# A change to a kernel

A Trainium2 kernel in raw Bass. Each change is traced through the code before it is run; then its result is given, and at the end why.

## The inputs

From the reference program:

~~~python
D_MODEL = 1024
BATCH = 1
SEQ = 256
DEPTH = 2
DEC_BATCH = 8
DEC_SEQ = 16
PAST_LEN = 256
CHUNK = 64
MIX_WIDTH = D_MODEL
CONV_CH = 512
CONV_K = 31
POOL_CH = MIX_WIDTH - CONV_CH
POOL_WINDOWS = (2, 4, 8, 16)
POOL_GROUPS = 4
POOL_GC = POOL_CH // POOL_GROUPS
POOL_HIST = 15
D_FF = 2816
N_EXPERTS = 8
TOP_K = 2
EXPERT_FF = 2816
N_DENSE = (DEPTH + 1) // 2
N_MOE = DEPTH // 2
EPS = 1e-6
kernel_name = 'hybrid_conv_pool_stream_step'
_drawn_inputs = setup_inputs
def setup_inputs(seed: int = 0) -> dict:
    key = jax.random.key(seed)
    ks = jax.random.split(key, 24)
    f32 = jnp.float32
    def nrm(k, shape, s):
        return s * jax.random.normal(k, shape, f32)
    return {
        'x_prompt': nrm(ks[0], (BATCH, SEQ, D_MODEL), 1.0),
        'x_sample': nrm(ks[1], (DEC_BATCH, DEC_SEQ, D_MODEL), 1.0),
        'state_conv': nrm(ks[2], (DEPTH, DEC_BATCH, CONV_K - 1, CONV_CH), 0.5),
        'state_pool': nrm(ks[3], (DEPTH, DEC_BATCH, POOL_HIST, POOL_CH), 1.0),
        'norm_mix': 1.0 + nrm(ks[4], (DEPTH, D_MODEL), 0.05),
        'w_in': nrm(ks[5], (DEPTH, D_MODEL, 2 * CONV_CH + POOL_CH), D_MODEL ** -0.5),
        'conv_w': nrm(ks[6], (DEPTH, CONV_K, CONV_CH), CONV_K ** -0.5),
        'conv_b': nrm(ks[7], (DEPTH, CONV_CH), 0.02),
        'conv_ln_g': 1.0 + nrm(ks[8], (DEPTH, CONV_CH), 0.05),
        'conv_ln_b': nrm(ks[9], (DEPTH, CONV_CH), 0.02),
        'pool_w': nrm(ks[10], (DEPTH, POOL_GROUPS, POOL_GC, POOL_GC), POOL_GC ** -0.5),
        'pool_scale': 1.0 + nrm(ks[11], (DEPTH, POOL_CH), 0.1),
        'w_out': nrm(ks[12], (DEPTH, MIX_WIDTH, D_MODEL), MIX_WIDTH ** -0.5),
        'norm_ffn': 1.0 + nrm(ks[13], (DEPTH, D_MODEL), 0.05),
        'dense_w_gate': nrm(ks[14], (N_DENSE, D_MODEL, D_FF), D_MODEL ** -0.5),
        'dense_w_up': nrm(ks[15], (N_DENSE, D_MODEL, D_FF), D_MODEL ** -0.5),
        'dense_w_down': nrm(ks[16], (N_DENSE, D_FF, D_MODEL), D_FF ** -0.5),
        'router_w': nrm(ks[17], (N_MOE, D_MODEL, N_EXPERTS), D_MODEL ** -0.5),
        'router_b': nrm(ks[18], (N_MOE, N_EXPERTS), 0.01),
        'moe_w_gate': nrm(ks[19], (N_MOE, N_EXPERTS, D_MODEL, EXPERT_FF), D_MODEL ** -0.5),
        'moe_w_up': nrm(ks[20], (N_MOE, N_EXPERTS, D_MODEL, EXPERT_FF), D_MODEL ** -0.5),
        'moe_w_down': nrm(ks[21], (N_MOE, N_EXPERTS, EXPERT_FF, D_MODEL), EXPERT_FF ** -0.5),
        'norm_final': 1.0 + nrm(ks[22], (D_MODEL,), 0.05),
    }
def setup_inputs(seed=0):
    import zlib
    import numpy as np
    out = dict(_drawn_inputs(seed))
    spreads = {}
    factors = {}
    for name, (base, spread) in spreads.items():
        noise = np.random.default_rng([zlib.crc32(name.encode()), seed]).standard_normal(out[name].shape)
        drawn = base * np.exp(spread * noise) if base else spread * noise
        out[name] = __import__('jax').numpy.asarray(drawn.astype(out[name].dtype))
    for name, factor in factors.items():
        out[name] = (out[name] * factor).astype(out[name].dtype)
    return out
~~~

## The kernel

This version passes the check below. Parts that the changes do not touch are left out, as marked.

~~~python
from contextlib import ExitStack
import numpy as np
import concourse.bass as bass
from concourse import mybir
F32 = mybir.dt.float32
F32R = mybir.dt.float32r
I32 = mybir.dt.int32
U32 = mybir.dt.uint32
ALU = mybir.AluOpType
ACT = mybir.ActivationFunctionType
AXX = mybir.AxisListType.X
P = 128
D = 1024
KD = D // P
SEQ = 256
NSEQ, DSEQ = 8, 16
TOK = SEQ + NSEQ * DSEQ
NTB = TOK // P
CH = 512
NCB = CH // P
TAPS = 31
CHIST = TAPS - 1
# ... lines 23 to 28 left out
LAYERS = 2
TILE = 2048
CSEG = CHIST + DSEQ
CEXT = CHIST + SEQ + NSEQ * CSEG
PSEG = PHIST + DSEQ
PEXT = PHIST + SEQ + NSEQ * PSEG
# ... lines 35 to 44 stand in the diff
NST, NPST = len(STATES), 3
ST_BANK = [5, 2, 5, 6, 7, 0, 1]
PST_BUF = [0, 1, 1]
Z_BANK = [6, 7, 0, 1]
# ... lines 49 to 56 stand in the diff
def state_stores(i):
# ... lines 58 to 64 stand in the diff
GEN_WOUT = [[1] * 4, [8, 8, 9, 8]]
GEN_DENSE = [2, 2, 1, 1, 2, 2]
DENSE_UNITS = NF * NTB
# ... lines 68 to 83 left out
LAST = NE - 1
# ... lines 85 to 88 left out
def build(nc, a):
    ctx = ExitStack()
    with ctx:
        base = 16512
        at = {}
        def place(name, floats, dt=F32, offset=None, parts=P):
            o = at["next"] if offset is None else offset
            t = nc.alloc_sbuf_tensor_at(name, [parts, floats], dt, offset=base + o)
            if offset is None:
                at["next"] = (o + floats * 4 + 31) // 32 * 32
            at[name] = o
            return t
# ... lines 101 to 103 left out
        raw = place("raw", 6 * TILE)
# ... lines 105 to 110 left out
        ext = place("ext", e_floats)
        ident = place("ident", P)
# ... lines 113 to 119 left out
        s0 = (at["next"] + 31) // 32 * 32
        hist = place("hist", 3 * CH, offset=s0)
        pool_w = place("pool_w", NCB * P, offset=s0)
        sgm = place("sgm", WIN, offset=s0 + 2048)
        win_a = place("win_a", 271, offset=s0 + 3584)
# ... lines 125 to 130 stand in the diff
        ft_hi = place("ft_hi", 2 * FT, F32R, offset=at["ext"] + D * 4)
        ft_lo = place("ft_lo", 2 * FT, F32R, offset=at["ext"] + D * 4 + 2048)
        silu = place("silu", FT, offset=s0 + 4096)
        act_b = place("act_b", FT, offset=s0 + 5120)
        assert base + s0 + 6144 <= 229344
        oh, ol = at["a_hi"], at["a_lo"]
        xt = place("xt", KD * TOK, offset=oh)
        xT_hi = [place(f"xT_hi{i}", D, F32R, offset=oh + 4096 * i) for i in range(2)]
        xT_lo = [place(f"xT_lo{i}", D, F32R, offset=ol + 4096 * i) for i in range(2)]
        ye_hi = [place(f"ye_hi{i}", 512, F32R, offset=oh + at_) for i, at_ in enumerate((10240, 2048))]
        ye_lo = [place(f"ye_lo{i}", 512, F32R, offset=ol + at_) for i, at_ in enumerate((10240, 2048))]
# ... lines 142 to 179 left out
        xbuf = ext[:, 0:D]
        ybuf = ext[:, D:2 * D]
        back = [ext[:, 2 * D:3 * D], xbuf]
        x_rows = nc.dram_tensor("x_rows", (NE * NTB * P, D), F32, kind="Internal").ap()
        y_rows = nc.dram_tensor("y_rows", (NE * P, D), F32, kind="Internal").ap()
        ps = ctx.enter_context(nc.psum_tensor("ps", [P, 8, 512], F32))
        def cext(c):
            return ext[:, c * CEXT:(c + 1) * CEXT]
        def pext(g):
            o = NCB * CEXT + g * PEXT
            return ext[:, o:o + PEXT]
        def c_sample(c, off, n):
            return cext(c)[:, CHIST + SEQ:].rearrange("p (s t) -> p s t", t=CSEG)[:, :, off:off + n]
        def p_sample(g, off, n):
# ... lines 194 to 210 stand in the diff
            pooled, _, n = STATES[i]
            rows, seg = (PHIST, PSEG) if pooled else (CHIST, CSEG)
            return rows + seg * max(n - 1, 0)
        def state_cols(i, c):
            pooled, s, n = STATES[i]
            e = pext(c) if pooled else cext(c)
            hist_n, seg = (PHIST, PSEG) if pooled else (CHIST, CSEG)
            o = SEQ if n == 0 else hist_n + SEQ + s * seg + DSEQ
            return e[:, o:o + state_rows(i)]
        S = {n: sem(n) for n in (
            "x_loaded0 x_loaded1 x_loaded2 const_loaded prm_loaded_sp prm_loaded_act prm_loaded_pool "
            "prm_turned prm_ready mean_w_ready mhalf_ready ident_loaded gain_loaded "
            "first_loaded first_hi first_lo down_half "
            "ssq_done ms_ready rstd_ready gbc_loaded h_ready ht_done hT_hi hT_lo "
            "blk_done sig_done gated p_done "
            "hist_loaded hist_turned hist_ready ext_zeroed "
# ... lines 227 to 242 left out
        lo_ready = [sem(f"lo_ready{i}") for i in range(6)]
        def slot(t, i):
            return t[:, i * TILE:(i + 1) * TILE]
        def load(sp, s, uses, src, rows):
            if not isinstance(uses, int) or uses > 0:
                sp.wait_ge(lo_ready[s], uses)
            sp.dma_start(slot(raw, s).rearrange("p (k n) -> p k n", k=rows), src).then_inc(loaded[s], 16)
        def make_hi(act, s, uses):
            act.wait_ge(loaded[s], uses * 16 + 16)
            act.activation(slot(w_hi, s), slot(raw, s), ACT.Copy).then_inc(hi_ready[s], 1)
        def make_lo(dve, s, uses):
            dve.wait_ge(hi_ready[s], uses + 1)
            dve.tensor_tensor(slot(w_lo, s), slot(raw, s), slot(w_hi, s).bitcast(F32), ALU.subtract)\
               .then_inc(lo_ready[s], 1)
        def ht_bank(tb, half):
            return OUT_BANK[tb] + half
        def ht_view(t, tb, half):
            four = t[:, half * 4 * TOK:(half + 1) * 4 * TOK].rearrange("p (k t) -> p k t", t=TOK)
# ... lines 261 to 271 left out
        class Dense:
# ... lines 273 to 275 left out
            def at(self, k):
# ... lines 277 to 292 left out
        class Item:
# ... lines 294 to 298 left out
            def at(self, c, kind):
# ... lines 300 to 342 left out
        def sp_expert_tile(sp, it, c, kind):
            k, i = it.at(c, kind), int(kind[1])
            s = MOE_SLOT[k % 6]
            sp.wait_ge(lo_ready[s], it.uses(k))
            if kind[0] == "x":
                both = slot(raw, s).rearrange("p (k m n) -> p k m n", k=4, m=2)
                sp.dma_start(both[:, :, 0], of_expert(gate_rows, it.e, i)[:, :, 5 * 512:]).then_inc(loaded[s], 16)
                sp.dma_start(both[:, :, 1], of_expert(up_rows, it.e, i)[:, :, 5 * 512:]).then_inc(loaded[s], 16)
# ... lines 351 to 387 left out
        def mixture(eng, item, before=None, after=None):
# ... lines 389 to 415 left out
        def _(sp):
            def store(l, i):
                pooled, s0_, n = STATES[i]
                sp.wait_ge(S["st_copied"], NST * l + i + 1)
                rows, seg = (PHIST, PSEG) if pooled else (CHIST, CSEG)
                kind = "pool" if pooled else "conv"
                dst = a[f"new_{kind}_sample"][l] if n else a[f"new_{kind}_prompt"][l]
                b = PST_BUF[i] if pooled else i - NPST
                src = stage_p[b] if pooled else stage_c[:, b * CH:(b + 1) * CH]
                done = f"stp_stored{b}" if pooled else "stc_stored"
                for j in range(max(n, 1)):
                    sp.dma_start(dst[s0_ + j], src[j * seg:j * seg + rows, :]).then_inc(S[done], 16)
            xp = a["x_prompt"][0].rearrange("(t p) d -> t p d", p=P)
            rows = [xp[0], xp[1], a["x_sample"].rearrange("s t d -> (s t) d")]
            for tb in TB_ORDER:
                sp.dma_start(x[:, tb * D:(tb + 1) * D], rows[tb]).then_inc(S[f"x_loaded{tb}"], 16)
                if tb == TB_ORDER[1]:
# ... lines 433 to 439 stand in the diff
                              .then_inc(loaded[0] if m else S["first_loaded"], 16)
                        for n in range(LAYERS):
                            sp.dma_start(prm_rows[0:TAPS * NCB, (1 + n) * P:(2 + n) * P],
# ... lines 443 to 445 left out
                    load(sp, s, GEN_WIN[l][s], w[:, :, t * 256:(t + 1) * 256], KD)
                w = a["w_out"][l].rearrange("(t k p) n -> t p k n", p=P, k=2)
                for s, t in enumerate(WOUT_TILES):
                    load(sp, WOUT_SLOT[s], GEN_WOUT[l][s], w[t], 2)
                for i in range(NST):
                    store(l, i)
                sp.wait_ge(S["stc_stored"], 16 * CST_STORES * (l + 1))
                if l == 0:
                    for kind in "gu":
                        sp_tile(sp, dense, kind, 0, 0)
# ... lines 456 to 461 stand in the diff
                if it.done is None:
                    return
                sp.wait_ge(S["y_stored"], 16 * 2 * NTB)
                sp.wait_ge(S["x_turned"], 2 * it.n)
                sp.dma_start(xbuf, x_rows.rearrange("(b p) d -> b p d", p=P)[bass.ds(NTB * it.e + it.blk, 1)]
                             .rearrange("o p d -> (o p) d")).then_inc(S["x_again"], 16)
                for c, kind in MOE_ORDER:
                    sp_expert_tile(sp, it, c, kind)
            for e, c, kind in list(MOE_MAIN)[2:]:
                sp_expert_tile(sp, MAIN[e], c, kind)
            mixture(sp, item)
# ... lines 473 to 521 left out
        def expert_hi(act, it, k):
# ... lines 523 to 525 left out
            act.wait_ge(loaded[s], 16 * it.loads(k) + (32 if k in (TWICE_MAIN if it.done is None else TWICE_PAIR) else 16))
            act.activation(slot(w_hi, s), slot(raw, s), ACT.Copy).then_inc(hi_ready[s], 1)
        def expert_silu(act, it, c):
            act.wait_ge(S["tile_used"], it.used(it.at(c, "g1" if c < 5 else "x1")))
# ... lines 530 to 542 left out
        def expert_y(act, it):
            act.wait_ge(S["tile_used"], it.used(it.at(5, "d0")))
            if it.n:
                act.wait_ge(S["y_kept"], 16 * it.n)
            for i in range(2):
                act.activation(ybuf[:, i * 512:(i + 1) * 512], ps[:, i, :], ACT.Copy).then_inc(S["y_taken"], 1)
        def expert_ye(act, it):
            for i in range(2):
                if i == 0:
                    act.wait_ge(S["ye_half"], it.n - LAST + 1)
                else:
                    act.wait_ge(S["tile_used"], it.used(it.at(5, "d0")))
                act.activation(ye_hi[i][:, :], ps[:, i, :], ACT.Copy).then_inc(S["ye_hi_ready"], 1)
        @block.scalar
        def _(act):
            act.dma_start(ident[:, :], a["c_ident"]).then_inc(S["ident_loaded"], 16)
# ... lines 559 to 561 left out
            for l in range(LAYERS):
# ... lines 563 to 566 left out
                def first_hi(m):
                    act.wait_ge(loaded[0] if m else S["first_loaded"], 16)
                    act.activation(block_of(w_hi, 0, m), block_of(raw, 0, m), ACT.Copy)\
# ... lines 570 to 576 left out
                    first_hi(1)
                if l == 0:
                    make_hi(act, 1, GEN_WIN[l][1])
# ... lines 580 to 603 stand in the diff
                    stored = l * pst_stores(b) + sum(state_stores(n) for n in range(i) if PST_BUF[n] == b)
                    if stored:
                        act.wait_ge(S[f"stp_stored{b}"], 16 * stored)
                    act.activation(stage_p[b][0:state_rows(i), :], ps[0:state_rows(i), ST_BANK[i], 0:CH], ACT.Copy)\
                       .then_inc(S["st_copied"], 1)
                def diagonals(i, first, end):
                    c = 2 + i
                    for j in range(first, end):
                        col = C_CW + (l * TAPS + j) * NCB + c
                        act.activation(diag[i][:, j * P:(j + 1) * P], ident[:, :], ACT.Copy,
                                       scale=prm[:, col:col + 1]).then_inc(S["diag_ready"], 1)
                for s in range(2):
                    make_hi(act, WOUT_SLOT[s], GEN_WOUT[l][s])
                act.wait_ge(S["ext_zeroed"], 2 * l + 2)
                for g in range(NCB):
                    bank = WIN_BANK[P_BLK[g]]
                    act.wait_ge(S["blk_done"], 12 * l + P_BLK[g] + 1)
                    act.activation(pext(g)[:, PHIST:PHIST + SEQ], ps[:, bank, 0:SEQ], ACT.Copy)\
                       .then_inc(S["p_done"], 1)
                    act.activation(p_sample(g, PHIST, DSEQ), streams(ps[:, bank, SEQ:TOK]), ACT.Copy)\
# ... lines 624 to 635 left out
                def bias(c):
                    return prm[:, C_CB + 4 * l + c:C_CB + 4 * l + c + 1]
                def normalize(i):
                    tb = TB_ORDER[i]
                    act.wait_ge(S["shift_ready"], NTB * l + i + 1)
                    act.activation(y_all(i), ln_psum(i), ACT.Identity, scale=ln_rstd[:, tb:tb + 1],
                                   bias=ln_shift[:, tb:tb + 1]).then_inc(S["yn_ready"], 1)
                def gain_silu(i):
                    act.wait_ge(S["yn_turned"], NTB * l + i + 1)
                    for c in range(NCB):
                        ins = act.activation(y_sb(i, c), ps[:, LN_BANK[i], c * P:(c + 1) * P], ACT.Silu,
                                             scale=prm[:, C_LG + 4 * l + c:C_LG + 4 * l + c + 1],
                                             bias=prm[:, C_LB + 4 * l + c:C_LB + 4 * l + c + 1])
                    ins.then_inc(S["c_done"], 1)
                    act.wait_ge(S["c_done"], NTB * l + i + 1)
                    act.activation(ht_view(a_hi, TB_ORDER[i], 0), y_all(i), ACT.Copy).then_inc(S["c_hi"], 1)
                act.wait_ge(lo_ready[2], GEN_WIN[l][2] + 1)
                for i in range(NPST, NST):
                    rows, b = state_rows(i), i - NPST
                    act.wait_ge(S["st_turned"], NST * l + i + 1)
                    act.activation(stage_c[0:rows, b * CH:(b + 1) * CH], ps[0:rows, ST_BANK[i], 0:CH], ACT.Copy)\
# ... lines 657 to 666 stand in the diff
                    if g == 3:
                        normalize(0)
                    act.activation(a_hi[:, (4 + g) * TOK:(5 + g) * TOK], ps[:, Z_BANK[g], 0:TOK], ACT.Copy,
                                   scale=prm[:, C_PS + 4 * l + g:C_PS + 4 * l + g + 1]).then_inc(S["z_hi"], 1)
                gain_silu(0)
                for i in range(2):
                    if l == 0:
# ... lines 674 to 689 stand in the diff
                normalize(2)
                gain_silu(1)
                gain_silu(2)
# ... lines 693 to 713 left out
            act.wait_ge(S["y_blk"], NTB * LAYERS)
# ... lines 715 to 718 left out
            def item(it):
# ... lines 720 to 727 left out
                for c in range(NX):
# ... lines 729 to 749 left out
                    if c == 1 and it.done is None and it.n == 0:
                        act.wait_ge(S["lg_ready"], 1)
                        for tb in range(NTB):
                            act.activation(gate[:, tb * NE:(tb + 1) * NE], lg[:, tb * NE:(tb + 1) * NE], ACT.Exp,
                                           bias=rmax[:, NTB + tb:NTB + tb + 1]).then_inc(S["exp_done"], 1)
                    if c == 1 and it.closes:
                        act.wait_ge(S["pt_turned"], it.n - LAST + 1)
                        act.activation(pt[:, :], ps[:, 2, 0:NTB * P], ACT.Copy).then_inc(S["pt_ready"], 1)
# ... lines 758 to 788 left out
            for b in range(2):
                act.wait_ge(S[f"stp_stored{b}"], 16 * LAYERS * pst_stores(b))
            act.wait_ge(S["stc_stored"], 16 * LAYERS * CST_STORES)
        @block.vector
        def _(dve):
# ... lines 794 to 819 left out
            def gated(l, c):
                bank = WIN_BANK[A_BLK[c]]
                dve.wait_ge(S["sig_done"], 4 * l + c + 1)
                if c == 0:
                    dve.wait_ge(S["ext_zeroed"], 2 * l + 2)
                dve.tensor_tensor(cext(c)[:, CHIST:CHIST + SEQ], ps[:, bank, 0:SEQ], sgm[:, 0:SEQ], ALU.mult)
                dve.tensor_tensor(c_sample(c, CHIST, DSEQ), streams(ps[:, bank, SEQ:TOK]), streams(sgm[:, SEQ:TOK]),
                                  ALU.mult).then_inc(S["gated"], 1)
            steps = [0]
            turn = {}
            def conv(l, *jobs):
                for t in range(max(end - first for _, _, first, end in jobs)):
                    for c, sample, first, end in jobs:
                        j = first + t
# ... lines 834 to 843 stand in the diff
                            ins = dve.tensor_scalar(o, src, w, None, ALU.mult)
                        else:
                            dve.wait_ge(S["conv_step"], turn[c, sample])
                            ins = dve.scalar_tensor_tensor(out=o, in0=src, scalar=w, in1=o, op0=ALU.mult, op1=ALU.add)
                        ins.then_inc(S["conv_step"], 1)
                        steps[0] += 1
                        turn[c, sample] = steps[0]
            def moments(l, i):
                tb = TB_ORDER[i]
                dve.wait_ge(S["y_turned"], NTB * l + i + 1)
                link(dve.bn_stats(out=bn[:, 6 * tb:6 * tb + 6], in_=ps[:, LN_BANK[i], :]))
# ... lines 855 to 862 left out
            def c_low(l, i):
                tb = TB_ORDER[i]
                dve.wait_ge(S["c_hi"], NTB * l + i + 1)
                dve.tensor_tensor(ht_view(a_lo, tb, 0), y_all(i), ht_view(a_hi, tb, 0).bitcast(F32), ALU.subtract)\
                   .then_inc(S["c_lo"], 1)
# ... lines 868 to 893 left out
            def expert_act(it, c):
                dve.wait_ge(S["m_silu_done"], it.chunk(c))
                dve.wait_ge(S["tile_used"], it.used(it.at(c, "u1" if c < 5 else "x1")))
# ... lines 897 to 940 left out
            dve.memset(mean_w[:, :], 1.0 / CH).then_inc(S["mean_w_ready"], 1)
            dve.memset(mhalf[:, :], -0.5).then_inc(S["mhalf_ready"], 1)
            for l in range(LAYERS):
                n = 2 * l
                if l == 0:
                    def first_lo(m):
                        dve.wait_ge(hi_ready[0] if m else S["first_hi"], 1)
                        dve.tensor_tensor(block_of(w_lo, 0, m), block_of(raw, 0, m), block_of(w_hi, 0, m).bitcast(F32),
                                          ALU.subtract).then_inc(lo_ready[0] if m else S["first_lo"], 1)
# ... lines 950 to 963 left out
                    dve.wait_ge(S["prm_ready"], 1)
                else:
# ... lines 966 to 988 left out
                    norm_row(n, 2)
                    dve_hT(n, 1, (0,))
                    dve_hT(n, 0, (1,))
# ... lines 992 to 1018 stand in the diff
                    o = (4 + g) * TOK
                    dve.scalar_tensor_tensor(out=a_lo[:, o:o + TOK], in0=ps[:, Z_BANK[g], 0:TOK],
# ... lines 1021 to 1030 stand in the diff
                    add_y(TB_ORDER[i], Y_BANK[TB_ORDER[i]])
                def early_lo(i):
                    if i == 0:
# ... lines 1034 to 1109 left out
            dve.wait_ge(S["y_blk"], NTB * LAYERS)
# ... lines 1111 to 1241 left out
        def _(pe):
# ... lines 1243 to 1281 left out
            def unit_gu(f, l, between=None):
                c, i = divmod(l, NTB)
                tb = TB_ORDER[i]
                if i == 0:
                    for kind in "gu":
                        pe.wait_ge(lo_ready[f.slot(kind, c)], f.uses(kind, c) + 1)
# ... lines 1288 to 1305 left out
            def unit_down(f, l, shift, halves=False):
                c, place = divmod(l, NTB)
                tb = TB_ORDER[place]
                if place == 0:
                    pe.wait_ge(lo_ready[f.slot("d", c)], f.uses("d", c) + 1)
# ... lines 1311 to 1314 left out
                order = [(i, dh) for i in range(2) for dh in range(2)]
                if halves:
                    order = [(i, dh) for dh in range(2) for i in range(2)]
# ... lines 1318 to 1333 left out
            def expert_in(it, c, kind):
                k, half = it.at(c, kind), int(kind[1])
                s = MOE_SLOT[k % 6]
                pe.wait_ge(lo_ready[s], it.uses(k) + 1)
# ... lines 1338 to 1349 left out
            def expert_out(it, c, kind):
                k, half = it.at(c, kind), int(kind[1])
                s = MOE_SLOT[k % 6]
                pe.wait_ge(lo_ready[s], it.uses(k) + 1)
# ... lines 1354 to 1456 left out
            for l in range(LAYERS):
                if l == 0:
                    warm_f32(10, 5)
                else:
                    s = WIN_SLOT[l][0]
                    pe.wait_ge(lo_ready[s], GEN_WIN[l][s] + 1)
                for i in range(NTB):
                    pe_hT(2 * l, i)
                    if l:
                        keep_warm(4, 7, WIN_SLOT[l][0])
# ... lines 1467 to 1470 left out
                def turn_prm():
                    pe.wait_ge(S["prm_loaded_sp"], 16 * LAYERS)
                    pe.wait_ge(S["prm_loaded_act"], 16 * PRM_ACT)
                    pe.wait_ge(S["prm_loaded_pool"], 16 * (len(PRM_ROWS) - PRM_ACT))
                    pe.transpose(ps[:, 6, 0:C_CW], prm_rows[0:C_CW, 0:P], ident[0:C_CW, 0:C_CW])
                    for i in range(LAYERS):
                        n = TAPS * NCB
                        ins = pe.transpose(ps[:, 6, C_CW + i * n:C_CW + (i + 1) * n],
                                           prm_rows[0:n, (1 + i) * P:(2 + i) * P], ident[0:n, 0:n])
                    ins.then_inc(S["prm_turned"], 1)
                def states(i):
                    for c in range(NCB):
                        ins = pe.transpose(ps[0:state_rows(i), ST_BANK[i], c * P:(c + 1) * P], state_cols(i, c),
                                           ident[:, :])
                    ins.then_inc(S["st_turned"], 1)
                for j in range(12):
                    s, m = WIN_SLOT[l][j // 2], j % 2
                    if l == 0 and j == 0:
# ... lines 1489 to 1498 stand in the diff
                        if j == 0 and k % 4 == 0:
                            pe.wait_ge(S["hT_lo"], 12 * l + (3 + l if k < 4 else 6))
                        o = s * TILE + k * 256 + m * P
                        ins = product(pe, ps[:, WIN_BANK[j], 0:TOK], w_hi[:, o:o + P], w_lo[:, o:o + P],
                                      blk(a_hi, k), blk(a_lo, k), k == 0, k == KD - 1)
# ... lines 1504 to 1514 stand in the diff
                                rows = hist[0:120, g * CH + c * P:g * CH + (c + 1) * P]
                                ins = pe.transpose(ps[:, 2 + c, g * 120:(g + 1) * 120], rows, ident[0:120, 0:120])
                            ins.then_inc(S["hist_turned"], 1)
                    if j == 8:
                        pe.wait_ge(S["p_done"], 8 * (l + 1))
                        pe.wait_ge(S["hist_ready"], 2 * NCB * (l + 1))
                        states(0)
                        states(1)
                    if j == 9:
                        pe.wait_ge(S["st_copied"], NST * l + 1)
                        states(2)
                pe.wait_ge(S["st_copied"], NST * l + NPST)
                def conv_samples(i):
                    c = 2 + i
# ... lines 1529 to 1535 stand in the diff
                    pe.wait_ge(S["y_ready"], 2 * l + min(i, 1) + 1)
                    for c in range(NCB):
                        ins = pe.transpose(ps[:, LN_BANK[i], c * P:(c + 1) * P], y_sb(i, c), ident[:, :])
                    ins.then_inc(S["y_turned"], 1)
                def turn_back(i):
                    pe.wait_ge(S["yn_ready"], NTB * l + i + 1)
                    for c in range(NCB):
                        ins = pe.transpose(ps[:, LN_BANK[i], c * P:(c + 1) * P], y_sb(i, c), ident[:, :])
                    ins.then_inc(S["yn_turned"], 1)
                def w_out(i, part, tiles=(0, 1), halves=(0, 1)):
                    tb = TB_ORDER[i]
                    for s in tiles:
                        s += 2 * part
                        pe.wait_ge(lo_ready[WOUT_SLOT[s]], GEN_WOUT[l][s] + 1)
                        for q in range(2):
                            e = 2 * WOUT_TILES[s] + q
                            for dh in halves:
                                o, m = e * TOK + tb * P, WOUT_SLOT[s] * TILE + q * D + dh * 512
                                ins = product(pe, ps[:, Y_BANK[tb] + dh, :], a_hi[:, o:o + P], a_lo[:, o:o + P],
                                              w_hi[:, m:m + 512], w_lo[:, m:m + 512],
# ... lines 1556 to 1562 stand in the diff
                    states(i)
                conv_samples(1)
                pe.wait_ge(S["poolw_loaded"], 16 * (l + 1))
                def mix(g):
                    pe.wait_ge(S["st_copied"], NST * l + NPST + g + 1)
                    pe.wait_ge(S["z_in"], 4 * l + g + 1)
                    pe.matmul(ps[:, Z_BANK[g], 0:SEQ], pool_w[:, g * P:(g + 1) * P],
                              pext(g)[:, PHIST:PHIST + SEQ], start=True, stop=True)
                    pe.matmul(streams(ps[:, Z_BANK[g], SEQ:TOK]), pool_w[:, g * P:(g + 1) * P],
                              p_sample(g, PHIST, DSEQ), start=True, stop=True).then_inc(S["z_done"], 1)
# ... lines 1573 to 1579 stand in the diff
                mix(2)
                mix(3)
                pe.wait_ge(lo_ready[WOUT_SLOT[0]], GEN_WOUT[l][0] + 1)
# ... lines 1583 to 1585 left out
                for g in range(NCB):
# ... lines 1587 to 1589 left out
                pe.wait_ge(S["c_lo"], NTB * l + 1)
                w_out(0, 1).then_inc(S["y_blk"], 1)
# ... lines 1592 to 1597 left out
                if l == 0:
                    pe_hT(2 * l + 1, 0)
                    pe.wait_ge(S["c_lo"], NTB * l + 2)
                    w_out(1, 1).then_inc(S["y_blk"], 1)
                else:
                    pe_xT(0)
                    pe.wait_ge(S["c_lo"], NTB * l + 2)
# ... lines 1605 to 1607 left out
                    w_out(1, 1, (1,)).then_inc(S["y_blk"], 1)
                    pe.wait_ge(S["c_lo"], NTB * l + 3)
# ... lines 1610 to 1616 left out
                    w_out(2, 1, (1,), (1,)).then_inc(S["y_blk"], 1)
# ... lines 1618 to 1624 left out
                if l == 0:
                    pe.wait_ge(S["c_lo"], NTB * l + 3)
                    w_out(2, 1).then_inc(S["y_blk"], 1)
                    pe.wait_ge(S["y_blk"], NTB * (l + 1))
# ... lines 1629 to 1643 left out
        def _(pool):
# ... lines 1645 to 1649 left out
            def rsqrt(out, src, width, ready, n, done):
                pool.wait_ge(S[ready], n)
                pool.tensor_tensor(out, src, mhalf[:, 0:1].to_broadcast([P, width]), ALU.pow).then_inc(S[done], 1)
# ... lines 1653 to 1661 left out
            def load_gain(n):
                pool.dma_start(gbc, GAINS[n].to_broadcast([P, D])).then_inc(S["gbc_loaded"], 16)
            def load_history(l):
# ... lines 1665 to 1667 left out
                pool.dma_start(hist[0:120, 2 * CH:3 * CH], a["state_pool"][l].rearrange("s t c -> (s t) c"))\
                    .then_inc(S["hist_loaded"], 16)
            pool.wait_ge(S["mhalf_ready"], 1)
            for l in range(LAYERS):
# ... lines 1672 to 1677 left out
                    load_history(1)
                pool.wait_ge(S["ht_done"], ht_count(2 * l, 2, 1))
                pool.memset(ext[:, 0:NCB * CEXT].rearrange("p (c t) -> p c t", t=CEXT)[:, :, 0:CHIST], 0.0)\
# ... lines 1681 to 1688 stand in the diff
                pool.wait_ge(S["p_done"], 8 * (l + 1))
                pool.wait_ge(S["hist_ready"], 2 * NCB * (l + 1))
                pool.wait_ge(S["const_loaded"], 16)
                pool.wait_ge(S["st_turned"], NST * l + NPST)
                pool.wait_ge(S["stp_stored0"], 16 * (l + 1) * pst_stores(0))
                for g in range(NCB):
                    w = 2 << g
                    for prompt in (True, False):
                        if prompt:
                            e = pext(g)[:, 0:PHIST + SEQ]
                            bufs = [win_a[:, 0:271], win_b[:, 0:271]]
                            sl = lambda ap, lo, hi: ap[:, lo:hi]
                            n = PHIST + SEQ
# ... lines 1702 to 1706 left out
                        src, k = e, 1
                        for step in range(g + 1):
# ... lines 1709 to 1711 left out
                            src, k = dst, 2 * k
# ... lines 1713 to 1727 left out
                pool.wait_ge(S["c_lo"], NTB * l + 1)
# ... lines 1729 to 1791 left out
_OUTS = [("y_prompt", (1, SEQ, D)), ("y_sample", (NSEQ, DSEQ, D)), ("new_conv_prompt", (LAYERS, 1, CHIST, CH)),
         ("new_pool_prompt", (LAYERS, 1, PHIST, CH)), ("new_conv_sample", (LAYERS, NSEQ, CHIST, CH)),
         ("new_pool_sample", (LAYERS, NSEQ, PHIST, CH))]
def constants():
    i = np.arange(P)
    e = np.arange(NE)
    return {
        "c_ident": np.eye(P, dtype=np.float32),
        "c_tri": ((i[:, None] < i[None, :]) / float(CH)).astype(np.float32),
        "c_iota": np.broadcast_to(i, (P, P)).astype(np.float32),
        "c_inv": np.broadcast_to(1.0 / (np.arange(16) + 1.0), (P, 16)).astype(np.float32),
        "c_xrow": np.tile(NTB * P * e, (P, NTB)).astype(np.float32),
        "c_yrow": np.tile(P * (e - LAST), (P, NTB)).astype(np.float32),
# ... lines 1805 to 1810 stand in the diff
    from concourse import mybir as _mybir
# ... lines 1812 to 1817 stand in the diff
        args[name] = nc.dram_tensor(f"in_{name}", v.shape, _mybir.dt.from_np(v.dtype), kind="ExternalInput").ap()
    for name, shape in _OUTS:
        args[name] = nc.dram_tensor(f"out_{name}", shape, _mybir.dt.float32, kind="ExternalOutput").ap()
# ... lines 1821 to 1823 left out
~~~

## The check

Each version is built for the chip and then run in the instruction-level simulator with its race detector on. The run must end, and the outputs must be finite and agree with the reference within bounds. A version can fail by a data race, a semaphore race, a deadlock, NaN or inf, wrong values, a read of memory that it has not written, or a refusal by the build. The simulator fills memory that was never written with NaN and refuses most reads of bytes that still belong to an earlier tile. The race detector takes semaphore waits and drains, with what follows from them, as order. Queue order serves between TensorE's matmuls and transposes, except in the row-tile case below; on another engine it does not order a compute instruction's write after an earlier compute instruction's read, whatever the distance. It also counts as data races, when nothing orders them, two engines on one PSUM bank and 32-partition quadrant, reads included; two matmuls from different row tiles of one tiling mode into one bank and quadrant; and two Pool instructions in which different Q7 cores both read or both write the same 16 partitions, the cores being counted from each operand's start partition. A wait on an engine's compute instruction covers its earlier compute instructions. Most reads of SBUF or PSUM bytes last written under another tensor's name are refused, padding included.

## Change 1, to the kernel above

~~~diff
--- before.py
+++ after.py
@@ -35,10 +35,9 @@
 WIN = TOK
 C_CB, C_LG, C_LB, C_PS, C_NF, C_CW = 0, 8, 16, 24, 32, 40
 NPRM = C_CW + LAYERS * TAPS * NCB
-WIN_TILES = [0, 2, 4, 5, 1, 3]
 WIN_SLOT = [[0, 1, 2, 3, 4, 5], [0, 1, 2, 3, 5, 4]]
 WIN_BANK = [0, 1, 6, 7] * 3
-A_BLK, B_BLK, P_BLK = [0, 1, 8, 9], [2, 3, 10, 11], [4, 5, 6, 7]
+A_BLK, B_BLK, P_BLK = [0, 2, 8, 10], [1, 3, 9, 11], [4, 5, 6, 7]
 WOUT_TILES = [2, 3, 0, 1]
 WOUT_SLOT = [0, 1, 4, 5]
 STATES = [(True, 0, 4), (True, 4, 4), (True, 0, 0), (False, 0, 3), (False, 3, 3), (False, 6, 2), (False, 0, 0)]
@@ -49,8 +48,7 @@
 TB_ORDER = [2, 0, 1]
 OUT_BANK = [2, 4, 0]
 Y_BANK = [6, 4, 0]
-LN_BANK = [3, 2, 3]
-LN_ROWS = 1024
+LN_BANK = [5, 3, 2]
 LOGIT_ORDER = [0, 1, 2]
 LOGIT_BANK = [0, 6, 7]
 PLACE = [TB_ORDER.index(tb) for tb in range(NTB)]
@@ -58,7 +56,6 @@
     return max(STATES[i][2], 1)
 CST_STORES = sum(max(n, 1) for pooled, _, n in STATES if not pooled)
 CONV_STEPS = 2 * TAPS + NCB * TAPS
-PAIR_STEPS = CONV_STEPS - 4
 def pst_stores(b):
     return sum(state_stores(i) for i in range(NPST) if PST_BUF[i] == b)
 GEN_WIN = [[0] * 6, [7, 7, 7, 7, 8, 7]]
@@ -125,6 +122,7 @@
         win_b = place("win_b", 271, offset=s0 + 4704)
         stage_p = [place("stage_p0", CH, offset=s0 + 3584), place("stage_p1", CH, offset=s0)]
         stage_c = place("stage_c", 4 * CH, offset=at["raw"] + 2 * TILE * 4)
+        y_prompt = place("y_prompt", NCB * SEQ, offset=at["raw"])
         prm_rows = place("prm_rows", 3 * P, offset=at["w_lo"] + 5 * TILE * 4)
         diag = [place("diag2", 32 * P, offset=at["w_hi"] + 2 * TILE * 4),
                 place("diag3", 32 * P, offset=at["w_lo"] + 2 * TILE * 4)]
@@ -194,17 +192,20 @@
             return pext(g)[:, PHIST + SEQ:].rearrange("p (s t) -> p s t", t=PSEG)[:, :, off:off + n]
         def streams(ap):
             return ap.rearrange("p (s t) -> p s t", t=DSEQ)
+        def sample_psum(c):
+            return ps[:, 3 if c < 2 else 5, (c % 2) * P:(c % 2 + 1) * P]
+        def prompt_psum(c):
+            return (ps[:, 3, SEQ:2 * SEQ], ps[:, 4, 0:SEQ], ps[:, 2, 0:SEQ], ps[:, 2, SEQ:2 * SEQ])[c]
         def y_sb(i, c):
             if i == 0:
                 return cext(c)[:, CHIST + SEQ:CHIST + SEQ + P]
-            o = LN_ROWS + c * SEQ + (i - 1) * P
-            return ext[:, o:o + P]
+            o = c * SEQ + (i - 1) * P
+            return y_prompt[:, o:o + P]
         def y_all(i):
             if i == 0:
                 four = ext[:, 0:NCB * CEXT].rearrange("p (c t) -> p c t", t=CEXT)
                 return four[:, :, CHIST + SEQ:CHIST + SEQ + P]
-            four = ext[:, LN_ROWS:LN_ROWS + NCB * SEQ].rearrange("p (c t) -> p c t", t=SEQ)
-            return four[:, :, (i - 1) * P:i * P]
+            return y_prompt[:, :].rearrange("p (c t) -> p c t", t=SEQ)[:, :, (i - 1) * P:i * P]
         def ln_psum(i):
             return ps[:, LN_BANK[i], :].rearrange("p (c t) -> p c t", t=P)
         def state_rows(i):
@@ -433,7 +434,7 @@
                     sp.dma_start(gbc, GAINS[0].to_broadcast([P, D])).then_inc(S["gain_loaded"], 16)
             for l in range(LAYERS):
                 w = a["w_in"][l].rearrange("(k p) n -> p k n", p=P)
-                for s, t in zip(WIN_SLOT[l], WIN_TILES):
+                for t, s in enumerate(WIN_SLOT[l]):
                     if l == 0 and s == 0:
                         for m in range(2):
                             sp.dma_start(block_of(raw, 0, m), w[:, :, t * 256 + m * P:t * 256 + (m + 1) * P])\
@@ -456,6 +457,7 @@
                 else:
                     for kind in ("g0", "g1"):
                         sp_expert_tile(sp, MAIN[0], 0, kind)
+                sp.wait_ge(S["c_lo"], NTB * (l + 1))
                 if l == 0:
                     sp_dense(sp, dense)
             def item(it):
@@ -580,24 +582,24 @@
                     act.wait_ge(S["prm_turned"], 1)
                     act.activation(prm[:, :], ps[:, 6, 0:NPRM], ACT.Copy).then_inc(S["prm_ready"], 1)
                     act.wait_ge(S["prm_ready"], 1)
-                for s in WIN_SLOT[l][2:4]:
-                    make_hi(act, s, GEN_WIN[l][s])
                 for c in range(NCB):
                     act.wait_ge(S["hist_turned"], NCB * l + c + 1)
                     act.activation(c_sample(c, 0, CHIST), ps[:, 2 + c, 0:240].rearrange("p (s t) -> p s t", t=CHIST),
                                    ACT.Copy).then_inc(S["hist_ready"], 1)
                     act.activation(p_sample(c, 0, PHIST), ps[:, 2 + c, 240:360].rearrange("p (s t) -> p s t", t=PHIST),
                                    ACT.Copy).then_inc(S["hist_ready"], 1)
+                make_hi(act, WIN_SLOT[l][2], GEN_WIN[l][WIN_SLOT[l][2]])
                 def sigmoid(c):
                     act.wait_ge(S["blk_done"], 12 * l + B_BLK[c] + 1)
                     if 4 * l + c:
                         act.wait_ge(S["gated"], 4 * l + c)
                     act.activation(sgm[:, :], ps[:, WIN_BANK[B_BLK[c]], 0:TOK], ACT.Sigmoid)\
                        .then_inc(S["sig_done"], 1)
+                sigmoid(0)
+                make_hi(act, WIN_SLOT[l][3], GEN_WIN[l][WIN_SLOT[l][3]])
+                sigmoid(1)
                 make_hi(act, WIN_SLOT[l][4], GEN_WIN[l][WIN_SLOT[l][4]])
-                sigmoid(0)
                 make_hi(act, WIN_SLOT[l][5], GEN_WIN[l][WIN_SLOT[l][5]])
-                sigmoid(1)
                 def copy_state(i):
                     act.wait_ge(S["st_turned"], NST * l + i + 1)
                     b = PST_BUF[i]
@@ -657,10 +659,15 @@
                        .then_inc(S["st_copied"], 1)
                 make_hi(act, WOUT_SLOT[2], GEN_WOUT[l][2])
                 make_hi(act, WOUT_SLOT[3], GEN_WOUT[l][3])
+                def prompt_y(c):
+                    return act.activation(y_prompt[:, c * SEQ:(c + 1) * SEQ], prompt_psum(c), ACT.Identity, bias=bias(c))
                 act.wait_ge(S["conv_a_done"], l + 1)
+                act.wait_ge(lo_ready[WOUT_SLOT[0]], GEN_WOUT[l][0] + 1)
+                prompt_y(0)
+                prompt_y(1)
                 act.wait_ge(S["pe_conv_done"], 2 * l + 2)
                 for c in range(NCB):
-                    ins = act.activation(y_sb(0, c), ps[:, 3, c * P:(c + 1) * P], ACT.Identity, bias=bias(c))
+                    ins = act.activation(y_sb(0, c), sample_psum(c), ACT.Identity, bias=bias(c))
                 ins.then_inc(S["y_ready"], 1)
                 for g in range(NCB):
                     act.wait_ge(S["z_done"], 4 * l + g + 1)
@@ -674,16 +681,8 @@
                         act_ffn_tile(act, dense, "gu"[i], 0)
                     else:
                         expert_hi(act, MAIN[0], i)
-                act.wait_ge(S["y_blk"], NTB * l + 1)
-                act.activation(ext[:, LN_ROWS:LN_ROWS + SEQ], ps[:, 4, 0:SEQ], ACT.Identity, bias=bias(0))
-                def prompt_y(c):
-                    o = LN_ROWS + c * SEQ
-                    src = ps[:, 5, 0:SEQ] if c == 3 else ps[:, 2, (c - 1) * SEQ:c * SEQ]
-                    return act.activation(ext[:, o:o + SEQ], src, ACT.Identity, bias=bias(c))
-                act.wait_ge(S["conv_step"], CONV_STEPS * l + PAIR_STEPS)
-                prompt_y(1)
+                act.wait_ge(S["conv_step"], CONV_STEPS * (l + 1))
                 prompt_y(2)
-                act.wait_ge(S["conv_step"], CONV_STEPS * (l + 1))
                 prompt_y(3).then_inc(S["y_ready"], 1)
                 act_square(act, n + 1, 0)
                 normalize(1)
@@ -834,10 +833,9 @@
                         if j >= end:
                             continue
                         if sample:
-                            o, src = streams(ps[:, 3, c * P:(c + 1) * P]), c_sample(c, j, DSEQ)
+                            o, src = streams(sample_psum(c)), c_sample(c, j, DSEQ)
                         else:
-                            o = (ps[:, 4, 0:SEQ], ps[:, 2, 0:SEQ], ps[:, 2, SEQ:2 * SEQ], ps[:, 5, 0:SEQ])[c]
-                            src = cext(c)[:, j:j + SEQ]
+                            o, src = prompt_psum(c), cext(c)[:, j:j + SEQ]
                         col = C_CW + (l * TAPS + j) * NCB + c
                         w = prm[:, col:col + 1]
                         if j == 0:
@@ -992,27 +990,26 @@
                     dve_hT(n, 2, (0,))
                     dve_hT(n, 1, (1,))
                     dve_hT(n, 2, (1,))
-                for s in WIN_SLOT[l][2:5]:
-                    make_lo(dve, s, GEN_WIN[l][s])
                 gated(l, 0)
+                dve.wait_ge(S["gated"], 4 * l + 1)
+                dve.wait_ge(S["hist_ready"], 2 * NCB * (l + 1))
+                conv(l, (0, True, 0, 10), (0, False, 0, 10))
                 gated(l, 1)
                 dve.wait_ge(S["gated"], 4 * l + 2)
-                dve.wait_ge(S["hist_ready"], 2 * NCB * (l + 1))
-                conv(l, (0, True, 0, TAPS), (1, True, 0, TAPS), (0, False, 0, TAPS))
+                conv(l, (0, True, 10, TAPS), (0, False, 10, TAPS))
+                conv(l, (1, True, 0, TAPS), (1, False, 0, TAPS))
                 dve.wait_ge(S["conv_step"], steps[0])
                 dve.sem_inc(S["conv_a_done"], 1)
-                dve.wait_ge(S["st_copied"], NST * l + 2)
-                conv(l, (1, False, 0, 3))
                 gated(l, 2)
                 dve.wait_ge(S["gated"], 4 * l + 3)
-                conv(l, (1, False, 3, 7), (2, False, 0, 4))
+                dve.wait_ge(S["st_copied"], NST * l + 2)
+                conv(l, (2, False, 0, 4))
                 gated(l, 3)
                 dve.wait_ge(S["gated"], 4 * l + 4)
-                dve.wait_ge(S["st_copied"], NST * l + NPST)
-                three = lambda t, n: conv(l, (1, False, 7 + t, 7 + t + n), (2, False, 4 + t, 4 + t + n), (3, False, t, t + n))
-                three(0, 14)
+                two = lambda t, n: conv(l, (2, False, 4 + t, 4 + t + n), (3, False, t, t + n))
+                two(0, 19)
                 moments(l, 0)
-                three(14, 1)
+                two(19, 2)
                 shift(l, 0)
                 for g in range(NCB):
                     dve.wait_ge(S["z_hi"], 4 * l + g + 1)
@@ -1021,10 +1018,9 @@
                                              scalar=prm[:, C_PS + 4 * l + g:C_PS + 4 * l + g + 1],
                                              in1=a_hi[:, o:o + TOK].bitcast(F32), op0=ALU.mult,
                                              op1=ALU.subtract).then_inc(S["z_lo"], 1)
-                three(15, 3)
+                two(21, 3)
                 c_low(l, 0)
-                three(18, 6)
-                conv(l, (2, False, 28, TAPS), (3, False, 24, 27))
+                two(24, 3)
                 conv(l, (3, False, 27, TAPS))
                 def add(i):
                     dve.wait_ge(S["y_blk"], NTB * l + i + 1)
@@ -1489,10 +1485,10 @@
                         pe.wait_ge(S["first_lo"], 1)
                     elif m == 0 or j == 1:
                         pe.wait_ge(lo_ready[s], GEN_WIN[l][s] + 1)
-                    if j in (4, 5):
-                        pe.wait_ge(S["gated"], 4 * l + j - 3)
-                    if j in (6, 7):
-                        pe.wait_ge(S["sig_done"], 4 * l + j - 5)
+                    if l == 0 and j == 2:
+                        pe.wait_ge(S["prm_ready"], 1)
+                    if j in (4, 6):
+                        pe.wait_ge(S["gated"], 4 * l + j // 2 - 1)
                     if j >= 8:
                         pe.wait_ge(S["p_done"], 8 * l + 2 * (j - 8) + 2)
                     for k in range(KD):
@@ -1504,11 +1500,9 @@
                     ins.then_inc(S["blk_done"], 1)
                     if l == 0 and j == 0:
                         turn_prm()
-                    if j == 1:
+                    if j == 0:
                         if l:
                             pe.wait_ge(S["x_added"], 12)
-                        else:
-                            pe.wait_ge(S["prm_ready"], 1)
                         pe.wait_ge(S["hist_loaded"], 32 * (l + 1))
                         for c in range(NCB):
                             for g in range(3):
@@ -1529,7 +1523,7 @@
                     pe.wait_ge(S["gated"], 4 * l + c + 1)
                     for j in range(TAPS):
                         pe.wait_ge(S["diag_ready"], (2 * l + i) * TAPS + j + 1)
-                        ins = pe.matmul(streams(ps[:, 3, c * P:(c + 1) * P]), diag[i][:, j * P:(j + 1) * P],
+                        ins = pe.matmul(streams(sample_psum(c)), diag[i][:, j * P:(j + 1) * P],
                                         c_sample(c, j, DSEQ), start=j == 0, stop=j == TAPS - 1)
                     ins.then_inc(S["pe_conv_done"], 1)
                 def turn_y(i):
@@ -1556,7 +1550,6 @@
                                               s == 0 and q == 0, s == 3 and q == 1)
                     return ins
                 pe.wait_ge(S["hist_ready"], 2 * NCB * (l + 1))
-                pe.wait_ge(S["conv_a_done"], l + 1)
                 conv_samples(0)
                 pe.wait_ge(S["gated"], 4 * (l + 1))
                 for i in range(NPST, NST):
@@ -1573,7 +1566,7 @@
                 def warm_mixers(n):
                     w = w_hi[:, WOUT_SLOT[0] * TILE:WOUT_SLOT[0] * TILE + 256]
                     for _ in range(n):
-                        pe.matmul(ps[:, 4, 256:512], w[:, 0:P], w, start=True, stop=True)
+                        pe.matmul(ps[:, 3, 0:256], w[:, 0:P], w, start=True, stop=True)
                 mix(0)
                 turn_y(0)
                 mix(1)
@@ -1681,8 +1674,10 @@
                     .then_inc(S["ext_zeroed"], 1)
                 pool.memset(ext[:, NCB * CEXT:].rearrange("p (c t) -> p c t", t=PEXT)[:, :, 0:PHIST], 0.0)\
                     .then_inc(S["ext_zeroed"], 1)
-                pool.wait_ge(S["prm_ready"], 1)
-                make_lo(pool, WIN_SLOT[l][5], GEN_WIN[l][WIN_SLOT[l][5]])
+                for s in WIN_SLOT[l][2:]:
+                    if l == 0 and s == 5:
+                        pool.wait_ge(S["prm_ready"], 1)
+                    make_lo(pool, s, GEN_WIN[l][s])
                 for s in range(2):
                     make_lo(pool, WOUT_SLOT[s], GEN_WOUT[l][s])
                 pool.wait_ge(S["ext_zeroed"], 2 * l + 2)
@@ -1805,6 +1800,10 @@
         "c_side": np.broadcast_to(np.stack([e[None, :] < e[:, None], e[None, :] > e[:, None]], 1).reshape(1, -1),
                                   (P, 2 * NE * NE)).astype(np.float32),
     }
+def paired_columns(w):
+    a, b, p = range(NCB), range(NCB, 2 * NCB), range(2 * NCB, 3 * NCB)
+    order = [a[0], b[0], a[1], b[1], *p, a[2], b[2], a[3], b[3]]
+    return np.asarray(w).reshape(LAYERS, D, 3 * NCB, P)[:, :, order].reshape(LAYERS, D, 3 * CH)
 def kernel(**inputs):
     import numpy as _np
     import concourse.bacc as _bacc
@@ -1812,6 +1811,7 @@
     from concourse.bass_utils import run_bass_kernel_spmd as _run
     nc = _bacc.Bacc("TRN2", target_bir_lowering=False, num_devices=1)
     arrays, args = {}, {}
+    inputs["w_in"] = paired_columns(inputs["w_in"])
     for name, value in list((n, inputs[n]) for n in _INS) + list(constants().items()):
         v = _np.ascontiguousarray(value)
         arrays[f"in_{name}"] = v
~~~

### Trace

1. Hunks in order.
   - `WIN_TILES` goes; `A_BLK`/`B_BLK` become `[0,2,8,10]`/`[1,3,9,11]`.
   - `LN_BANK` becomes `[5,3,2]`; `LN_ROWS` and `PAIR_STEPS` go.
   - `y_prompt` (1024 floats) is placed over raw slot 0.
   - `sample_psum`: bank 3 for c=0,1 and bank 5 for c=2,3. `prompt_psum`: bank 3 upper half, bank 4, then the two halves of bank 2.
   - `y_sb`/`y_all` use `y_prompt`.
   - SP loads tiles in order and gains a `c_lo` wait.
   - ACT: hist copies come first, then hi copies interleaved with sigmoids; `prompt_y` is split in two.
   - DVE: lo work removed, convolution reordered.
   - PE: waits changed, hist transposes moved to j=0, `conv_a_done` wait dropped, warm matmuls go to bank 3.
   - Pool: makes four lo tiles.
   - Host: `paired_columns`.

2. Do the permuted columns match the blocks? The order is a0 b0 a1 b1 p0..p3 a2 b2 a3 b3, 12 entries. Block j holds permuted columns 128j, since tile t=j//2 and m=j%2. A at 0,2,8,10, B at 1,3,9,11 and P at 4..7 agree. The old tiles `[0,2,4,5,1,3]` show a in columns 0:512, b in 512:1024 and p after. Values are preserved.

3. Window bank reuse, `WIN_BANK = [0,1,6,7]*3`.
   - j=2 writes bank 6, which `turn_prm` filled; the added `prm_ready` wait (l=0) covers ACT's read.
   - j=4 (bank 0) waits `gated` 4l+1, the read of a0. j=5 (bank 1) held b0, read by sigmoid(0); gated(0) waited `sig_done`, so the j=4 wait covers it.
   - j=6 waits 4l+2 for bank 6, and by the same chain bank 7 at j=7.
   - j=8..11 wait `p_done`.
   Closed.

4. Hist transposes at j=0 write banks 2..5. Are the hT copies out of those banks finished? At k=4 of block 0 PE has waited `hT_lo` ≥ 12l+6, six half copies. `x_added` ≥ 12 is still waited first in layer 1. The hist SBUF area overlaps `sgm`, but ACT waits all four `hist_turned` before sigmoid(0). The wait that first guards `hist_loaded` at layer 0 is in unseen lines.

5. Does the new order make a cycle? ACT: hist copies need j=0; hi slot 2; sigmoid(0) needs blk_done 2; hi slot 3; sigmoid(1) needs blk_done 4 and gated 1; hi of the last two. DVE: gated(0) needs `ext_zeroed`, which Pool raises before its lo loop; ten taps need `hist_ready`; gated(1). Pool's lo slots 2,3 feed j=4..7. PE's j=6 needs gated 2, whose inputs end at j=3. SP loads w_out slots 4,5 after Pool's lo there, and Pool's lo needs only loads issued before. No cycle.

6. Weight overwrites. w_out hi into slots 0,1 still follows sigmoid(1), which waited blk_done 4l-relative 4, and blocks 0..3 are those using slots 0,1. Pool's lo of slot 5 at l=0 overwrites `prm_rows`; `pool.wait_ge(S["prm_ready"], 1)` precedes it. Layer 1 order 2,3,5,4 matches ACT's.

7. Bank 3 and 4 during convolution. DVE waits `hist_ready` 8(l+1) before tap 0, so ACT has left them. States go to 5,2,5,6,7,0,1. DVE first writes bank 2 after `st_copied` NST·l+2, which is the copy of state 1. PE first writes bank 5 in `conv_samples(0)` after `st_copied` NST·l+3, covering state 2. Dropping `conv_a_done` exposes nothing there, since DVE's part is in bank 3 and PE's in bank 5.
   The two PE groups in bank 5 run one after the other, disjoint columns: the second `start` clears only bits of a finished group. The Trainium skill's PSUM page says `first_mm` clears bits, not data.

8. ACT reads. `prompt_y(0)`/`(1)` (banks 3,4) follow `conv_a_done`, raised after `conv_step` reached every step so far. DVE is then in bank 2 only. Sample reads of banks 3 and 5 follow `pe_conv_done` 2l+2. The writes of `y_sb(0,c)` start at column 286 of cext; prompt taps read at most 30+255=285, and the sample and state readers are finished by those two waits.

9. Step counts: c=0: 10+21; c=1: 31; samples 62; c=2: 4+19+2+3+3=31; c=3: 19+2+3+3+4=31. Total 186 = `CONV_STEPS`. `prompt_y(2)`, `(3)` wait for all of them before reading bank 2.

10. Layer norm banks. `turn_y(0)` overwrites bank 5 after `y_ready` 2l+1, after ACT's sample reads. `turn_y(1)` (bank 3) and `turn_y(2)` (bank 2) wait 2l+2, after `prompt_y(3)`. The w_out results use banks 0,1, then 6,7, then 4,5; bank 5 is free once `c_lo` 1 follows gain_silu(0), bank 4 once `y_ready` passed. Banks 2 and 3 as a set serve blocks 1 and 2 as before; the hT calls in unseen lines could care about which comes first.

11. Warm matmuls in bank 3, columns 0:256. Could they meet ACT or DVE? Their calls are unseen, but the definition precedes `mix(0)`, `turn_y(0)`. In the passing version they shared bank 4 with ACT's read after `y_blk` 3l+1, so unordered calls after `w_out(0, 1)` would have collided. Calls between `turn_y(0)` and that point have ACT's bank 3 reads behind `y_ready`, and `turn_y(1)` cannot run yet in the old sequence. A call position beyond that is not shown.

12. `y_prompt` over raw slot 0: 4096 bytes of 8192. Readers of the w_out tile are ACT's hi and Pool's lo; `lo_ready[WOUT_SLOT[0]]` ≥ GEN+1 covers both, because lo waited `hi_ready`. Next writer: a load after `sp.wait_ge(S["c_lo"], NTB * (l + 1))`; `c_low(l, 2)` is the final reader. The g,u tiles loaded before that wait: which slots? The mapping is unseen, but they already waited `stc_stored`, which protects raw slot 2, and `GEN_DENSE` gives slots 2,3 the lowest generation. Slots 2,3 fit. All 1024 columns are written under this name before `turn_y(1)`.

13. Does the new SP wait starve anyone? ACT before gain_silu(2) takes only the two tiles loaded earlier. DVE's `early_lo` is partly unseen; if it needed a third tile before `c_low(l, 2)` there would be a deadlock, with nothing printed to suggest it.

14. Pool's lo is an SBUF-only subtract, a form Pool already ran; no PSUM operand. `y_prompt` adds no space.

15. Weighing: no fault was met. The riskiest access is `y_prompt` over raw slot 0, closed by the `lo_ready` wait before and the `c_lo` wait after. Remaining doubt lies in unseen warm-up and early-lo positions. The forecast is a pass.

Verdict before the run: it passes the check (chance of passing: 80 in 100).

### Result

The version passed the check. It also gave the right result on a Trainium2 chip.

## Why change 1 passed

A near version failed with a data race:

~~~text
PsumBankConflict: PSUM bank conflict (core 0): PE WRITE(ps) and the earlier Activation READ(ps) both use PSUM bank 6, partitions 0-31, and nothing orders them: the earlier instruction is Activation instruction #16 and engine PE is only synchronized with Activation instructions through #15.
Prior Instruction I-1190 : ACT Activation wait:S[prm_turned]>=1 out=[dt.float32@prm_58_set:[[288, 128], [1, 288]]] in=[dt.float32@ps_set+3072:[[4096, 128], [1, 288]], 0, 1, 0] func=ActivationFunctionType.Copy  update:S[prm_ready]++1
[cut]
~~~

From that version to this one (the hunks that bear on the fault; 15 others are left out):

~~~diff
--- before.py
+++ after.py
@@ -1491,4 +1486,6 @@
                     elif m == 0 or j == 1:
                         pe.wait_ge(lo_ready[s], GEN_WIN[l][s] + 1)
+                    if l == 0 and j == 2:
+                        pe.wait_ge(S["prm_ready"], 1)
                     if j in (4, 6):
                         pe.wait_ge(S["gated"], 4 * l + j // 2 - 1)
~~~

The change moves the history transposes from after block 1 to after block 0 (in layer 0, behind `turn_prm`) and removes the old `prm_ready` wait on PE after block 1. `turn_prm` still fills `ps[:, 6, 0:NPRM]`, 288 columns, and ACT copies them to `prm`. Block j=2 then writes bank 6, because `WIN_BANK` is `[0, 1, 6, 7] * 3`. What keeps it right is `if l == 0 and j == 2:` with `pe.wait_ge(S["prm_ready"], 1)`.

The near version lacks exactly that pair. Its message names the ACT copy that waits `prm_turned`, reads 288 columns of bank 6 and increments `prm_ready`, against a PE write to bank 6. The write is likely block j=2, whose id is cut. PE was synchronized only through Activation #15, and the copy is #16. #15 is likely `make_hi(act, 1, ...)`, reached through the slot 1 `lo_ready` wait.

The rule comes from the check and the message: two engines on one bank and quadrant need an order. The Trainium skill's PSUM page states the same hazard for the chip, reads included. The other new risk, `y_prompt` over raw slot 0, is bounded by `lo_ready[WOUT_SLOT[0]]` before its writes and by the `c_lo` wait before later loads. No run isolates those two waits.

The trace in hindsight. The forecast was right. Step 3 decided it, naming the bank 6 reuse and the `prm_ready` wait.

Step 4: "The wait that first guards `hist_loaded` at layer 0 is in unseen lines" is false; `pe.wait_ge(S["hist_loaded"], 32 * (l + 1))` is printed and gives 32 at l=0.
Step 6: "blk_done 4l-relative 4" is false; the value is 12l+4.
Step 8: "DVE is then in bank 2 only" is false; `gated(l, 2)` and `gated(l, 3)` read banks 0 and 6, and `moments(l, 0)` reads bank 5 after `turn_y(0)`.

Steps 10, 11, 12 and 13 rested partly on left-out lines. Step 12 guessed slots 2 and 3 from `GEN_DENSE`, which says nothing of the layer 1 expert tiles. The pass settles these doubts for the simulator.

To carry over. When PE blocks are reordered or a wait after a block is removed, list for each reused PSUM bank every other engine's last read, one-off setup copies included, and find the wait that puts it before the next PE write.
